# A change to a kernel

A Trainium2 kernel in Tile. Each change is traced through the code before it is run; then its result is given, and at the end why.

## The inputs

From the reference program:

~~~python
D_MODEL = 1024
BATCH = 1
SEQ = 1024
DEPTH = 1
RET_HEADS = 4
RET_DK = 256
RET_DV = 512
RET_CHUNK = 128
RET_QK_W = RET_HEADS * RET_DK
RET_V_W = RET_HEADS * RET_DV
ATT_GROUPS = ((128, 1), (512, 4), (2048, 16))
N_ATT_GROUPS = len(ATT_GROUPS)
ATT_HEADS_PER_GROUP = 4
ATT_HEAD_DIM = 128
ATT_GROUP_W = ATT_HEADS_PER_GROUP * ATT_HEAD_DIM
N_ATT_HEADS = N_ATT_GROUPS * ATT_HEADS_PER_GROUP
REL_BUCKETS = 32
REL_MAX_DIST = 2048
D_FF = 4 * D_MODEL
N_BRANCHES = 2
RMS_EPS = 1e-6
GN_EPS = 1e-5
ROPE_BASE = 10000.0
IN_SIZES = ([RET_QK_W, RET_QK_W, RET_V_W, RET_V_W]
            + [ATT_GROUP_W] * (3 * N_ATT_GROUPS)
            + [D_MODEL] * N_BRANCHES)
IN_COLS = sum(IN_SIZES)
IN_OFFSETS = [sum(IN_SIZES[:i + 1]) for i in range(len(IN_SIZES) - 1)]
kernel_name = "hybrid_retention_dilated_attn_block"
_drawn_inputs = setup_inputs
def setup_inputs(seed: int = 0) -> dict:
    key = jax.random.key(seed)
    ks = jax.random.split(key, 18)
    nrm = jax.random.normal
    f32 = jnp.float32
    return {
        "x": nrm(ks[0], (BATCH, SEQ, D_MODEL), f32),
        "c": nrm(ks[1], (BATCH, D_MODEL), f32),
        "w_ada": nrm(ks[2], (DEPTH, D_MODEL, 6 * D_MODEL), f32) * D_MODEL ** -0.5,
        "b_ada": nrm(ks[3], (DEPTH, 6 * D_MODEL), f32) * 0.02,
        "norm1_g": 1.0 + 0.02 * nrm(ks[4], (DEPTH, D_MODEL), f32),
        "w_in": nrm(ks[5], (DEPTH, D_MODEL, IN_COLS), f32) * D_MODEL ** -0.5,
        "rel_bias": nrm(ks[6], (REL_BUCKETS, N_ATT_HEADS), f32) * 0.5,
        "ret_gn_g": 1.0 + 0.02 * nrm(ks[7], (DEPTH, RET_V_W), f32),
        "ret_gn_b": 0.02 * nrm(ks[8], (DEPTH, RET_V_W), f32),
        "w_ret_out": nrm(ks[9], (DEPTH, RET_V_W, D_MODEL), f32) * RET_V_W ** -0.5,
        "w_att_out": nrm(ks[10], (DEPTH, ATT_GROUP_W, D_MODEL), f32) * ATT_GROUP_W ** -0.5,
        "w_o": nrm(ks[11], (DEPTH, D_MODEL, D_MODEL), f32) * D_MODEL ** -0.5,
        "norm2_g": 1.0 + 0.02 * nrm(ks[12], (DEPTH, D_MODEL), f32),
        "w_ff1": nrm(ks[13], (DEPTH, D_MODEL, D_FF), f32) * D_MODEL ** -0.5,
        "w_ff2": nrm(ks[14], (DEPTH, D_FF, D_MODEL), f32) * D_FF ** -0.5,
        "norm_f_g": 1.0 + 0.02 * nrm(ks[15], (D_MODEL,), f32),
    }
def setup_inputs(seed=0):
    import zlib
    import numpy as np
    out = dict(_drawn_inputs(seed))
    spreads = {}
    factors = {'norm1_g': 5.291,
     'ret_gn_g': 21.418,
     'ret_gn_b': 21.525,
     'norm2_g': 13.749,
     'norm_f_g': 21.063,
     'rel_bias': 14.762}
    for name, (base, spread) in spreads.items():
        noise = np.random.default_rng([zlib.crc32(name.encode()), seed]).standard_normal(out[name].shape)
        drawn = base * np.exp(spread * noise) if base else spread * noise
        out[name] = __import__('jax').numpy.asarray(drawn.astype(out[name].dtype))
    for name, factor in factors.items():
        out[name] = (out[name] * factor).astype(out[name].dtype)
    return out
~~~

## The kernel

This version passes the check below. Parts that the changes do not touch are left out, as marked.

~~~python
import itertools
import math
from contextlib import ExitStack
import numpy as np
import concourse.bass as bass
import concourse.tile as tile
from concourse import mybir
from concourse._compat import with_exitstack
F32 = mybir.dt.float32
F32R = mybir.dt.float32r
AF = mybir.ActivationFunctionType
ALU = mybir.AluOpType
AX = mybir.AxisListType
P = 128
D = 1024
S = 1024
NK = D // P
H = 4
C = 128
NC = S // C
# ... lines 21 to 33 left out
CS_ONE = 140
CS_MH = 141
CS_W = 149
# ... lines 37 to 42 left out
VC_W = 104
class Steps:
# ... lines 45 to 49 left out
        self.marks.append(sum(len(loads) for loads, _, _ in self.steps))
    def add(self, body, loads=(), manual=False):
        self.steps.append((list(loads), body, manual))
    def run(self, pre):
# ... lines 54 to 57 left out
        def issue(hold=None):
            state["hold"] = hold or state["hold"]
            while state["issued"] < min(state["hold"], state["used"] + self.depth):
                i = state["issued"]
                raw = self.pool.tile([P, 1024], F32, tag="raw", name=f"raw{i}")
                src = flat[i][0]
                nc.sync.dma_start(raw if len(src.shape) == 2 else raw.rearrange("p (a b) -> p a b", a=src.shape[1]), src)
                raws[i] = raw
                state["issued"] += 1
# ... lines 67 to 106 left out
def block_kernel(ctx, tc, io, stop=None, dbg=None):
    nc = tc.nc
    ctx.enter_context(tc.manual_schedule())
    def fv(t):
        return t.bitcast(F32)
    dram = ctx.enter_context(tc.tile_pool(name="dram", bufs=1, space=bass.MemoryType.DRAM))
    cst = ctx.enter_context(tc.tile_pool(name="cst", bufs=1))
    wraw = ctx.enter_context(tc.tile_pool(name="wraw", bufs=3))
    whl = ctx.enter_context(tc.tile_pool(name="whl", bufs=3))
# ... lines 116 to 127 left out
    def ps_s(name, shape=(P, 512)):
        return PS["p"].tile(list(shape), F32, tag="s", bufs=PS["n"], name=name)
    vec = cst.tile([P, VC_W], F32, name="vec")
    ct = cst.tile([P, CS_W], F32, name="ct")
    mods = cst.tile([P, 48], F32, name="mods")
    a1 = cst.tile([P, NK], F32, name="a1")
    a2 = cst.tile([P, NK], F32, name="a2")
    dsh = cst.tile([P, NK // 2], F32, name="dsh")
    pad = cst.tile([P, 2 * NK], F32, name="ng2")
    ng2 = pad[:, :NK]
    gnt = cst.tile([P, 64], F32, name="gnt")
    gnv = gnt[:, :32], gnt[:, 32:]
    ident = ct[:, CS_ID:CS_ID + P]
    ones = ct[:, CS_ONE:CS_ONE + 1]
    mhalf = ct[:, CS_MH:CS_MH + 8]
    SH1, SC1, G1, SH2, SC2, G2 = (8 * i for i in range(6))
    steps = Steps(nc, wraw, 3)
    def split_w(raw):
        hi = whl.tile([P, 1024], F32R, tag="wh", name=raw.name + "h")
        lo = whl.tile([P, 1024], F32R, tag="wl", name=raw.name + "l")
        nc.scalar.copy(hi, raw)
# ... lines 149 to 151 left out
    def mm3(outs, w, xs, first, last, skip=False):
        wh, wl = w
        for o, (xh, xl) in zip(outs, xs):
            nc.tensor.matmul(o, wl, xh, start=first, stop=False, skip_group_check=skip)
        for o, (xh, xl) in zip(outs, xs):
            nc.tensor.matmul(o, wh, xl, start=False, stop=False, skip_group_check=skip)
        for o, (xh, xl) in zip(outs, xs):
            nc.tensor.matmul(o, wh, xh, start=False, stop=last, skip_group_check=skip)
# ... lines 160 to 164 left out
    class Blocks:
# ... lines 166 to 170 left out
        def prep(self, *items):
            for q, n in items:
# ... lines 173 to 184 left out
                kind = self.slots.pop(0)
                t = self.place(kind, f"{self.name}w{q}{n}")
                nc.scalar.copy(t[:, :512], src)
# ... lines 188 to 195 left out
        def mm(self, q, n, ms=range(4)):
# ... lines 197 to 200 left out
            if ps[bank] is None:
                ps[bank] = ps_s(f"{self.name}p{q}{bank}")
# ... lines 203 to 206 left out
            if ms[-1] == 3 and self.kept(kind):
                self.slots.append(kind)
        def post(self, q, n):
            a, d, b, c = self.ps[q]
            if n == "11":
                self.t[q] = self.temps(f"{self.name}t{q}")
                nc.scalar.copy(self.t[q][0], a)
                return
            u, v = self.t[q]
            if n == "s1":
                nc.scalar.copy(v, d)
                self.held.add(q)
            elif n == "s2" and q in self.held:
# ... lines 220 to 222 left out
            elif n == "s2":
# ... lines 224 to 226 left out
            elif n == "12":
                self.out(q, "11", a)
            elif n == "22":
                self.out(q, "21", c, u)
            elif n == "s4":
                self.out(q, "12", u, d)
        def run(self, items, sums, before=lambda q, n: None, after=lambda q, n: None, ahead=()):
            items_ahead = lambda i: i + 1 < len(items) and items[i + 1][1] in ahead
            for i, (q, n) in enumerate(items):
                before(q, n)
                self.mm(q, n)
                if n in ahead:
                    self.post(q, n)
                while sums and len(self.slots) > 1:
                    self.prep(sums.pop(0))
                if not items_ahead(i):
                    self.flush()
                if n not in ahead and n != "s1":
# ... lines 245 to 248 left out
    cb = right0.tile([P, 1024], F32, name="cb")
    hpool_ctx = ExitStack()
    hpool = hpool_ctx.enter_context(tc.tile_pool(name="hpool", bufs=1))
    hh = [hpool.tile([P, S], F32R, name=f"hh{k}") for k in range(NK)]
    hl = [hpool.tile([P, S], F32R, name=f"hl{k}") for k in range(NK)]
    def halves(h, l):
        return [(h[:, :512], l[:, :512]), (h[:, 512:], l[:, 512:])]
    hx = [halves(hh[k], hl[k]) for k in range(NK)]
    decay = right0.tile([P, H * C], F32, name="decay")
    cs = right0.tile([P, 2, S], F32, name="cossin")
    x_ctx = ExitStack()
    xpool = x_ctx.enter_context(tc.tile_pool(name="xpool", bufs=1, reuse_waits="tile"))
    def x4(name, dt=F32):
        return xpool.tile([P, 1024], dt, tag="x", bufs=26, name=name)
    xt = [x4(f"xt{k}") for k in range(NK)]
    rb1 = x4("rb1")
    onehot = [x4("onehot0"), x4("onehot1")]
    rows = [x4("rows"), onehot[1][:, 384:]]
# ... lines 267 to 277 stand in the diff
        for b in range(nb):
            nc.tensor.matmul(ss[:, b:b + 1], acc[:, b * P:(b + 1) * P], ones, start=True, stop=True)
        if meanwhile:
            meanwhile()
        return rstd_of(ss[:, :nb], name, pool)
    def rstd_of(ss, name, pool):
        nb = ss.shape[1]
        rs = pool.tile([P, 8], F32, tag="rs", bufs=2, name=name + "rs")
        nc.vector.tensor_scalar(rs[:, :nb], ss, 1.0 / D, RMS_EPS, op0=ALU.mult, op1=ALU.add)
        nc.gpsimd.tensor_tensor(rs[:, :nb], rs[:, :nb], mhalf[:, :nb], op=ALU.pow)
        return rs
    def rstd_bcast(rs, b0, nb, name):
        rb = ps_s(name + "rb")
        for b in range(nb):
            nc.tensor.matmul(rb[:, b * P:(b + 1) * P], rs[:, b0 + b:b0 + b + 1].to_broadcast([P, P]),
                             ident, start=True, stop=True)
        return rb[:, :nb * P]
# ... lines 295 to 301 stand in the diff
    def startup(issue, prepare, limits):
        limits = iter(limits)
        first["release"] = lambda: issue(next(limits))
        crow, orow = x4("crow")[:1], x4("orow")[:1, :P]
# ... lines 306 to 350 stand in the diff
            nc.sync.dma_start(bias_d[g][a], src.to_broadcast([P, 384]))
    def mod1(k, parts=(SC1, SH1)):
        for i in parts:
            i += k
            t = early[i]
            nc.vector.scalar_tensor_tensor(t, t, 1.0, cb, op0=ALU.mult, op1=ALU.mult, accum_out=mods[:, i:i + 1])
    def mod_prep(i):
        def prep(raw):
            nc.vector.scalar_tensor_tensor(raw, raw, 1.0, cb, op0=ALU.mult, op1=ALU.mult,
                                           accum_out=mods[:, i:i + 1])
            nc.vector.tensor_add(mods[:, i:i + 1], mods[:, i:i + 1], vec[:, VC_BADA + i:VC_BADA + i + 1])
# ... lines 362 to 380 stand in the diff
        for i in ks:
            mm3(outs, wk(w, order[i]), hx[order[i]], i == 0, i == NK - 1)
    def proj_gen(ps, w):
        for k in range(NK):
            proj_mm(ps, w, [k])
            yield
    def at(gen, n, call):
        for i, _ in enumerate(gen):
            if i == n:
                call()
            yield
    def drain(gen):
        for _ in gen:
            pass
    def weave(main, n, fill, m, lag=0, rest=True):
        done = 0
        for i, _ in enumerate(main):
# ... lines 398 to 413 left out
    R_SMALL = {"sm": ([P, C], F32, 1), "kh": ([P, 2, P], F32R, 1), "kl": ([P, 2, P], F32R, 1), "smh": ([P, C], F32R, 2),
               "sml": ([P, C], F32R, 2)}
    def r_small(n, name):
        if n in R:
            return R.pop(n)
        shape, dt, bufs = R_SMALL[n]
        return R["p"].tile(shape, dt, tag=n, bufs=bufs, name=n + name)
    def j_tile(i):
        return R["p"].tile([P, 2, 4, C], F32R, tag="j", bufs=3, name=f"j{i}")
# ... lines 423 to 433 left out
    def copy_block():
        if copies:
            d, src, n, j = copies.pop(0)
            nc.sync.dma_start(d[n][j], io[src][WB[n], j])
            if n == "s3":
                quarter_sums(d, io[src], j)
# ... lines 440 to 453 left out
    def gn_signs():
        for i, v in enumerate((VC_GNG, VC_GNB)):
            nc.vector.tensor_copy(gnv[i][:, :16], vec[:, v:v + 16])
            nc.vector.tensor_scalar_mul(gnv[i][:, 16:], vec[:, v:v + 16], -1.0)
# ... lines 458 to 464 left out
    NG = H * NC
    qk_d = [dram.tile([P, 4, S], F32, name=f"qkd{h}") for h in range(H)]
    v_d = [dram.tile([P, NC, 2, DV], F32, name=f"vd{h}") for h in range(H)]
    def fetch_qk(i):
        h, c = divmod(i, NC)
        if i > 1:
            hd["qk", i] = R["p"].tile([P, 4, C], F32, tag="qk", bufs=4, name=f"qk{h}{c}")
            nc.sync.dma_start(hd["qk", i], qk_d[h][:, :, c * C:(c + 1) * C])
        elif i == 0:
            t = whl.tile([P, 1024], F32, tag="wl", name="qk01").rearrange("p (a b c) -> p a b c", a=2, b=4)
            for j in range(2):
                hd["qk", j] = t[:, j]
                nc.sync.dma_start(t[:, j], qk_d[0][:, :, j * C:(j + 1) * C])
    def fetch_v(i):
        h, c = divmod(i, NC)
# ... lines 480 to 488 left out
    def jit_qk(i):
        src = hd["qk", i]
        if i > 1:
            t = R.pop("j") if "j" in R else j_tile(i)
# ... lines 493 to 495 left out
        nc.scalar.copy(t[:, 0], src)
        nc.gpsimd.tensor_sub(t[:, 1], src, fv(t[:, 0]))
        hd["j", i] = t
    def s_kt(i):
        p = R["p"]
        g = i
        h, c = divmod(g, NC)
        t = hd["j", g]
        ps = ps_s(f"sT{h}{c}")
        for i in range(2):
            nc.tensor.matmul(ps[:, :2 * C], t[:, 0, 2 + i, :], t[:, :, i, :], start=i == 0, stop=False,
                             skip_group_check=True)
            nc.tensor.matmul(ps[:, :C], t[:, 1, 2 + i, :], t[:, 0, i, :], start=False, stop=i == 1,
                             skip_group_check=True)
        pk = ps_s(f"kT{h}{c}", (P, 2, P)) if c < NC - 1 else None
        if pk is not None:
# ... lines 512 to 514 left out
    def s_halves(g):
        h, c = divmod(g, NC)
        ps, pk = hd.pop(("sk", g))
        if pk is not None:
            kd = ct[:, CS_KDEC + h:CS_KDEC + h + 1]
# ... lines 520 to 524 left out
        nc.scalar.copy(sm, ps[:, :C])
        nc.vector.tensor_add(sm, sm, ps[:, C:2 * C])
        nc.vector.tensor_mul(sm, sm, decay[:, h * C:(h + 1) * C])
        hd["s", g] = (smh, sml)
        def rest():
            nc.scalar.copy(smh, sm)
            return lambda: nc.vector.tensor_sub(sml, sm, fv(smh))
        return rest
    def on_T(h, c):
        po = ps_s(f"oT{h}{c}", (P, 4, P))
        on = hd["o", h, c]
        if c == 0:
            hd["on", h] = [etile(f"on{h}{e}") for e in range(4)]
        for e in range(4):
            nc.tensor.transpose(po[:, e, :], on[:, e * P:(e + 1) * P], ident)
        for e in range(4):
            nc.scalar.copy(hd["on", h][e][:, c * C:(c + 1) * C], po[:, e, :])
# ... lines 542 to 556 left out
    def norm_bias(g):
        h, c = divmod(g, NC)
# ... lines 559 to 562 left out
    def normed(g):
        h, c = divmod(g, NC)
        po, _, gr = hd["o", h, c]
        nb = hd.pop("nb")
        on = R["p"].tile([P, DV], F32, tag="on", bufs=2, name=f"onm{h}{c}")
        nc.scalar.activation(on, po, AF.Identity, scale=gr, bias=nb)
        hd["o", h, c] = on
    def silu(h, e):
        hd["srg", h, e] = etile(f"srg{h}{e}")
        nc.scalar.activation(hd["srg", h, e], flat(hd["rgp"]), AF.Silu)
    def chunk(h, c, ahead, w=None):
        p = R["p"]
        g = NC * h + c
# ... lines 576 to 579 left out
        if g == 2:
            first["release"]()
# ... lines 582 to 586 left out
        if c % 4 == 0:
            if g > 0:
                silu(*divmod(g // 4 - 1, 2))
            hd["rgw"] = hd.pop("w")
            hd["rgp"] = ps_mm(f"rg{h}{c}")
        ks = ((0, 1, 2, 3), (4, 5), (6,), (7,))[c] if g < 4 else range(2 * (c % 4), 2 * (c % 4) + 2)
        early = int(c % 4 > 0)
# ... lines 594 to 601 left out
        elif g + 2 < NG:
# ... lines 603 to 607 left out
        if c < NC - 1:
# ... lines 609 to 612 left out
        gates(ks[:early])
        if c == 0:
            nc.vector.tensor_copy(flat(st), flat(kv))
        elif c < NC - 1:
            nc.vector.scalar_tensor_tensor(flat(st), flat(st), float(GAMMA[h] ** C), flat(kv),
# ... lines 618 to 624 left out
        po = ps_s(f"o{h}{c}")
# ... lines 626 to 630 left out
        if c < NC - 1:
            nc.scalar.copy(flat(sh), flat(kv if c == 0 else st))
# ... lines 633 to 636 left out
        if c % 4 == 0:
            gates(ks[early if g else 2:])
        if g > 1:
            on_T(*divmod(g - 2, NC))
        if c % 4:
            gates(ks[early:])
# ... lines 643 to 647 left out
        nc.vector.tensor_add(gr, ba[:, 1:2], ct[:, CS_EPS + h:CS_EPS + h + 1])
        nc.gpsimd.tensor_tensor(gr, gr, mhalf[:, 0:1], op=ALU.pow)
        hd["o", h, c] = po, ba, gr
        if low:
            low()
        if c < NC - 1:
            nc.vector.tensor_sub(flat(sl), flat(st), fv(flat(sh)))
        ahead(2)
        if gated:
            u_gated(h - 1, c - 2)
        if g == 0:
            jit_qk(g + 2)
        if g == NG - 1:
            norm_bias(g)
            normed(g)
            silu(h, 1)
    def wsplit(ap):
        return ap, split_w
    va_d = [dram.tile([S, 512], F32, name=f"vad{g}") for g in range(3)]
    aq_d = {(p, g, a): dram.tile([P, S], F32, name=f"aqd{p}{g}{a}") for p in range(2) for g in range(3) for a in range(2)}
    h12_d = [dram.tile([P, 2, 512], F32, name=f"h12d{m}") for m in range(4)]
    av = {}
# ... lines 670 to 686 stand in the diff
                t = x4(f"avo{g}{c}")
# ... lines 688 to 711 stand in the diff
                        if k + 2 < NK:
                            mod1(k + 2)
                    elif k + 2 < NK:
                        mod1(k + 2, (SC1,))
                        h1_low(k + 1)
                        mod1(k + 2, (SH1,))
                    else:
# ... lines 719 to 725 stand in the diff
                    for g in range(3):
                        nc.sync.dma_start(brow_d[g], bias_cut(rows, g)[:12])
                    avb_load(0)
                    avb_load(1)
                    for j in range(2):
                        avb_fetch(4, j)
                if k == 5:
                    for j in range(2):
                        avb_sum(j, "s1")
                    avb_load(2)
                    avb_load(3)
                if k == NK - 1:
                    for m in range(4):
                        nc.sync.dma_start(h12_d[m][:, 0], fv(hh[2 * m][:, 512:]))
                        nc.sync.dma_start(h12_d[m][:, 1], fv(hl[2 * m][:, 512:]))
                    sh = mods[:, SH1:SH1 + NK].rearrange("p (m j) -> p m j", j=2)
                    nc.vector.tensor_sub(dsh1, sh[:, :, 0], sh[:, :, 1])
        return body
    XA = {}
    for m in range(4):
        XA["11", m] = hh[2 * m][:, :512], hl[2 * m][:, :512]
        XA["21", m] = hh[2 * m + 1][:, :512], hl[2 * m + 1][:, :512]
        XA["22", m] = hh[2 * m + 1][:, 512:], hl[2 * m + 1][:, 512:]
        XA["t4", m] = hh[2 * m][:, 512:], hl[2 * m][:, 512:]
    def sums_of_h(name):
        low = None
        for m in range(4):
            k = 2 * m + 1
            e, o = xt[2 * m], xt[k]
            e0, e1, o0, o1 = e[:, :512], e[:, 512:], o[:, :512], o[:, 512:]
            sh = mods[:, SH1 + k:SH1 + k + 1]
# ... lines 757 to 759 left out
            elif name == "t3":
                r = e1
                nc.vector.scalar_tensor_tensor(r, e1, dsh1[:, m:m + 1], o1, op0=ALU.add, op1=ALU.subtract)
            elif name == "t2":
# ... lines 764 to 768 left out
            if name != "t4":
                t = x4(f"xa{name}{m}", F32R)
# ... lines 771 to 774 left out
            nc.scalar.copy(hi, r)
# ... lines 776 to 778 left out
    ABW = io["w_av"]
    def avb_tile(n, part, name):
        if n in (2, 4, 6) or n > 11:
            return x4(name, F32R)
        return whl.tile([P, 1024], F32R, tag="w" + part, name=name)
    def avb_load(m):
        AB["w", m] = x4(f"abr{m}")
# ... lines 786 to 799 left out
    def avb_fetch(i, j):
        n = ABSEQ[i]
        raw = AB["w", i, j] = cs[:, j] if n == "s3" else x4(f"abr{n}{j}")
# ... lines 803 to 805 left out
    def avb_split(m, j=None):
        n = m if j is None else 2 * m + j
        sign = 1.0 if j is None else float(VPLAN[ABSEQ[m]][1])
        if j is not None and ABSEQ[m] in ("s1", "s2", "s4"):
            raw = AB["s", j]
        else:
            raw = AB.pop(("w", m) if j is None else ("w", m, j))
        hi, lo = avb_tile(n, "h", f"abh{n}"), avb_tile(n, "l", f"abl{n}")
        nc.scalar.activation(hi, raw, AF.Copy, scale=sign)
# ... lines 815 to 819 left out
        if j is not None and ABSEQ[m] in ("s1", "s2"):
            avb_sum(j, {"s1": "s2", "s2": "s4"}[ABSEQ[m]])
    def avb_mm(i, m):
# ... lines 823 to 830 left out
        for p in range(4):
            if m == 0 and i > 0:
                avb_post(i - 1, p)
            if new and m == 0:
                AB["ps", bank, p] = ps_s(f"av{bank}{p}")
            xh, xl = (z[:, p * P:p * P + P] for z in XA[x, m])
            mm3([AB["ps", bank, p]], (xh, xl), [(wh, wl)], new and m == 0, m == 3, True)
    def avb_post(i, p):
        n = ABSEQ[i]
        ps = AB["ps", VPLAN[n][2], p]
        if n == "11":
            AB["r", p] = x4(f"abr{p}")
        r1, r2 = (AB["r", p][:, 512 * j:512 * j + 512] for j in range(2))
        if n in ("11", "s2"):
            nc.scalar.copy(r1, ps)
# ... lines 846 to 851 left out
        elif n == "s3":
            nc.vector.tensor_sub(r2, r2, ps)
        elif n == "22":
# ... lines 855 to 859 left out
        nc.sync.dma_start(va_d[int(blk[0])][c * C:(c + 1) * C], r1 if n == "s4" else r2)
    def av_blocks(ahead):
        def tables():
            nc.sync.dma_start(cs, io["cossin"])
            nc.sync.dma_start(decay, io["decay"])
# ... lines 865 to 897 left out
        src = io[{"g": "w_gate2", "a": "w_aq", "s": "w_rg2"}.get(pair[0]) or f"w_r{pair[1]}"]
# ... lines 899 to 902 left out
            r = wraw.tile([P, 1024], F32, tag="raw", name=f"wa{q}{part}")
        nc.sync.dma_start(r, src[2 * i + part - 1])
        BA.raw[q, part] = r
    def a_place(kind, name):
        return x4(name, F32R) if kind == "x" else whl.tile([P, 1024], F32R, tag=kind, name=name)
# ... lines 908 to 942 left out
    def rotate(q):
        _, t, h = PAIRS[q]
        u, v = BA.t[q]
        for hf in range(2):
            hs = slice(512 * hf, 512 * hf + 512)
# ... lines 948 to 958 left out
    def queries_keys(ahead):
# ... lines 960 to 970 left out
        def after(q, n):
# ... lines 972 to 984 left out
            if n == ORDER[-1] and PAIRS[q][0] == "r":
                while turns:
                    drain(turns.pop())
# ... lines 988 to 994 left out
        while turns:
            drain(turns.pop())
# ... lines 997 to 1010 left out
        lo, hi, sign = V["w", i, j], v_place(i, "h", j), float(VPLAN[VSEQ[i][1]][1])
        nc.scalar.activation(hi, fv(lo), AF.Copy, scale=sign)
# ... lines 1013 to 1015 left out
        lo, hi, sign = V.pop(("low", i, j))
# ... lines 1017 to 1032 left out
        ps = V["ps", VPLAN[n][2], p]
# ... lines 1034 to 1046 left out
            t = wraw.tile([P, 2, DV], F32R, tag="raw", name=f"vo{i}{p}")
# ... lines 1048 to 1125 left out
    A = {}
# ... lines 1127 to 1195 left out
        hi, lo = ring(f"kh{pair}{g}{a}"), ring(f"kl{pair}{g}{a}")
        src, h_, l_ = by_blocks(ps, g), shaped(hi, g), shaped(lo, g)
# ... lines 1198 to 1200 left out
    def scores_gen(pair, g, a):
# ... lines 1202 to 1205 left out
        for bank in SB[g]:
            ps = ps_s(f"sc{pair}{g}{a}{bank[0]}")
            col = 0
# ... lines 1209 to 1330 left out
    PT = {
# ... lines 1332 to 1339 left out
        for i, (q, half, k) in enumerate(bank):
# ... lines 1341 to 1347 left out
    def pv_mm(g, a, bank, pt, acc, seen):
        ph, pl = pt
        runs = []
        for i, (q, half, k) in enumerate(bank):
# ... lines 1352 to 1355 left out
        for i, q, k, n in runs:
# ... lines 1357 to 1360 left out
            first = bk not in seen
# ... lines 1362 to 1402 left out
    def weave_pv(main, n, pair, *groups):
        parts, waits = sum(4 * len(PT[g]) for g in groups), 2 * len(groups) + 1
        heavy = max(1.0, (parts - waits) / max(1, n - waits))
        total = parts + waits * (heavy - 1)
        done = share = 0
        for wait in pv(pair, *groups):
# ... lines 1409 to 1489 left out
        ps = ps_mm("gate9")
# ... lines 1491 to 1515 left out
    def k4_mm(ps, w, f, xs, ks=range(4)):
# ... lines 1517 to 1549 left out
        src = y_d[:, YB.index(b)] if b in YB else yt_d[b]
# ... lines 1551 to 1588 left out
        lo, hi = Q["w", i, s], r_place(i, "h", s)
# ... lines 1590 to 1598 left out
        hi, lo = Q["w", i, p // 2]
# ... lines 1600 to 1603 left out
        ps = Q["ps", RPLAN[n][2], p]
# ... lines 1605 to 1625 left out
    def r_final(blk, p):
        i, hf = 2 * p + int(blk[0]) - 1, int(blk[1]) - 1
        hs = slice(512 * hf, 512 * hf + 512)
        m, ga = G[1, i][:, hs], Q["ga", blk, p // 2][:, p % 2]
        if blk == "21":
            nc.vector.scalar_tensor_tensor(ga, Q["ps", "a", p], -1.0, ga, op0=ALU.mult, op1=ALU.mult)
# ... lines 1632 to 1691 left out
    def x1_load(f, src=None):
# ... lines 1693 to 1695 left out
    def norm_acc(x, f, key, pool):
# ... lines 1697 to 1701 left out
        else:
            sq = pool.tile([P, 512], F32, tag="nsq", bufs=2, name=f"sq{key}{f}")[:, :n]
            nc.scalar.activation(sq, x, AF.Square)
            (nc.vector if f == 7 else nc.gpsimd).tensor_add(G["acc", key], G["acc", key], sq)
    def wo_step(hf, f):
        def body(w):
# ... lines 1708 to 1716 left out
            hs = slice(512 * hf, 512 * hf + 512)
# ... lines 1718 to 1743 left out
            nc.vector.scalar_tensor_tensor(t, t, a2[:, k:k + 1], G["rb"], op0=ALU.mult, op1=ALU.mult)
# ... lines 1745 to 1765 left out
            t = wraw.tile([P, 1024], F32, tag="raw", name=f"w1r{q}{part}")
# ... lines 1767 to 1769 left out
        BF.raw[q, part] = t
# ... lines 1771 to 1814 left out
    def x_split(name, m, src, pool, tag, bufs, k=None):
# ... lines 1816 to 1825 left out
        nc.scalar.activation(hi, src, AF.Identity, bias=sh)
# ... lines 1827 to 1832 left out
            nc.vector.scalar_tensor_tensor(t, t, a2[:, k:k + 1], G["rb"], op0=ALU.mult, op1=ALU.mult)
# ... lines 1834 to 1904 left out
        for part in (1, 2):
# ... lines 1906 to 1967 left out
        lo = B["x", i, j]
        hi = G["p"].tile([P, S], F32R, tag="g1", bufs=8, name=f"b{i}{j}h")
# ... lines 1970 to 1988 left out
        hi, lo = mh(f"w2h{i}{p}"), mh(f"w2l{i}{p}")
        b_split(hi, lo, src)
        B["w", i, p] = hi, lo
    def b_mm(i, p):
        c, n = SEQ[i]
        bank = PLAN[n][1]
        if n in ("11", "s1", "12"):
            B["ps", bank, p] = ps_s(f"f2{bank}{i}{p}")
        ps, (wh, wl) = B["ps", bank, p], B["w", i, p]
# ... lines 1998 to 2000 left out
    def b_post(i, p):
# ... lines 2002 to 2004 left out
        g = mods[:, G2 + f:G2 + f + 1] if sign > 0 else ng2[:, f:f + 1]
        nc.vector.scalar_tensor_tensor(x, B["ps", bank, p], g, x, op0=ALU.mult, op1=ALU.add)
    def second_ahead(n):
        if n == "11":
            nc.vector.tensor_scalar_mul(ng2, mods[:, G2:G2 + NK], -1.0)
            b_load(0)
            b_raw(0, "21", 0)
        elif n == "s1":
# ... lines 2013 to 2016 left out
        elif n == "s3":
# ... lines 2018 to 2020 left out
        elif n == "12":
            for p in range(4):
                b_w(1, p)
        elif n == "22":
            b_load(1)
    def ff2_blocks(ahead):
        for i, (c, n) in enumerate(SEQ):
# ... lines 2028 to 2037 left out
            if i == len(SEQ) - 2:
                first["release"]()
            for p in range(4):
# ... lines 2041 to 2045 left out
                if B["post"]:
                    b_post(*B["post"].pop())
                B["post"].append((i, p))
                if i == len(SEQ) - 1 and p == 1:
                    b_flush()
                    ahead(1)
        b_flush()
        b_post(*B["post"].pop())
    def a_prep(t):
        def prep(raw):
            hi, lo = b_tiles(f"a{t}")
            nc.scalar.copy(hi, raw)
# ... lines 2058 to 2060 left out
    def ff2(c, j):
        def body(w):
            xs = [halves(*M["a", 4 * c + k]) for k in range(4)]
            for f in range(2):
                i = 2 * j + f
                ps = [ps_s(f"f2{c}{i}{hf}") for hf in range(2)]
                k4_mm(ps, w, f, xs)
                for hf in range(2):
                    x = G["x1", i][:, 512 * hf:512 * hf + 512]
                    nc.vector.scalar_tensor_tensor(x, ps[hf], mods[:, G2 + i:G2 + i + 1], x, op0=ALU.mult, op1=ALU.add)
# ... lines 2071 to 2073 left out
    def last_prep(j):
        def prep(raw):
            for f in range(2):
                src = raw[:, 512 * f:512 * f + 512]
                hi, lo = mh(f"wlh{j}{f}"), mh(f"wll{j}{f}")
                nc.scalar.copy(hi, src)
# ... lines 2080 to 2082 left out
    def ff2_last(r, j):
        t0, n = RUNS[r]
        hs = slice(t0, t0 + n)
        def body():
            for i in (2 * j, 2 * j + 1):
                ps = ps_s(f"f2l{r}{i}")[:, :n]
                for k in range(4):
                    hi, lo = M["a", nff - 4 + k]
                    mm3([ps], wk(WL[i], k), [(hi[:, hs], lo[:, hs])], k == 0, k == 3)
                x = G["x1", i][:, hs]
                nc.vector.scalar_tensor_tensor(x, ps, mods[:, G2 + i:G2 + i + 1], x, op0=ALU.mult, op1=ALU.add)
# ... lines 2094 to 2111 left out
    def fin_rows(r):
        G["rs", r] = rstd_rows(G["acc", f"nf{r}"], f"nf{r}", G["mp"])
    def fin_bcast(r):
        G["rb", r] = rstd_bcast(G["rs", r], 0, RUNS[r][1] // P, f"nf{r}")
    def fin_out(r, tiles):
        t0, n = RUNS[r]
        hs = slice(t0, t0 + n)
        for i in tiles:
# ... lines 2120 to 2122 left out
            nc.vector.scalar_tensor_tensor(o[:, i % 2, :], G["x1", i][:, hs], vec[:, VC_NF + i:VC_NF + i + 1],
                                           G["rb", r], op0=ALU.mult, op1=ALU.mult)
            if i % 2 == 1:
                nc.sync.dma_start(io["out"][i - 1:i + 1].rearrange("f p t -> p f t")[:, :, hs], o)
# ... lines 2127 to 2132 left out
        return t.rearrange("p (f t) -> p f t", f=2)
    nff = DFF // P
    steps.add(ff1, manual=True)
    steps.add(ff2_blocks, manual=True)
    behind = []
    for c in range(2 * NS, 7):
        for j in range(4):
            steps.add(ff2(c, j), [wsplit(io["w_ff2"][4 * (c - 2 * NS) + j])] + behind)
            behind = [(a_d[4 * c + 4 + j], a_prep(4 * c + 4 + j))]
    for r in range(3):
        for j in range(4):
            steps.add(ff2_last(r, j), behind + [(io["w_ff2"][28 - 8 * NS + j], last_prep(j))] if r == 0 else [])
            behind = []
    steps.run(startup)
    mh_ctx.close()
    gate_ctx.close()
    right_ctx.close()
    PS["ctx"].close()
# ... lines 2151 to 2156 stand in the diff
    return np.ascontiguousarray(t).reshape(n // P, P, -1)
def _k4(w):
    k = w.shape[0]
    t = w.reshape(k // 512, 4, P, 4, 2, P).transpose(0, 3, 2, 4, 1, 5)
    return np.ascontiguousarray(t).reshape(k // 512 * 4, P, 1024)
def _quads(w):
    k = w.shape[0]
    t = w.reshape(k // 1024, 4, 2, P, 2, 2, 2, P).transpose(0, 6, 2, 4, 3, 5, 1, 7)
    return np.ascontiguousarray(t).reshape(-1, P, 1024)
def _blocks(w):
    t = _quads(w).reshape(2, 4, 2, P, 1024).transpose(1, 3, 0, 2, 4)
    return np.ascontiguousarray(t.reshape(4, P, 4, 1024).transpose(0, 2, 1, 3))
def _vblocks(w):
    t = w.reshape(4, 2, P, 2, 2, 512).transpose(4, 1, 2, 3, 0, 5)
    return np.ascontiguousarray(t.reshape(4, P, 4, 1024).transpose(0, 2, 1, 3))
def _vcols(w, width):
    n = w.shape[1] // width
    kk = 1024 // width
    t = w.reshape(NK // kk, kk, P, n, width).transpose(3, 0, 2, 1, 4)
    return np.ascontiguousarray(t).reshape(n * (NK // kk), P, 1024)
def _vec(v):
    return np.asarray(v).reshape(-1, P).T
def _constants():
    f = np.float32
    half = 128
    inv = (f(10000.0) ** (-np.arange(half, dtype=f) / f(half))).astype(f)
    ang = inv[:, None] * np.arange(S, dtype=f)[None, :]
    cossin = np.stack([np.cos(ang), np.sin(ang)], axis=1).astype(f)
    cst = np.zeros((P, CS_W), f)
    decay = np.zeros((P, H * C), f)
    cst[:, CS_ID:CS_ID + P] = np.eye(P, dtype=f)
    i = np.arange(C, dtype=np.float64)
    for h in range(H):
        lg = math.log(GAMMA[h])
        decay[:, h * C:(h + 1) * C] = \
            np.where(i[None, :] >= i[:, None], np.exp(-lg * (i[:, None] + 1)), 0.0) / 16.0
        cst[:, CS_KDEC + h] = np.exp(lg * (C - 1 - i)) / 16.0
        cst[:, CS_EPS + h] = GN_EPS * np.exp(-2 * lg * (i + 1))
    cst[:, CS_ONE] = 1.0
    cst[:, CS_MH:CS_MH + 8] = -0.5
    def bucket(d):
        large = 16 + (np.log(np.maximum(d, 1).astype(f) / f(16)) / f(math.log(2048 / 16)) * f(16)).astype(np.int32)
        return np.where(d < 16, d, np.minimum(large, 31))
    onehot = np.zeros((33, 3, 384), f)
    y = np.arange(384)
    m = 255 - y
    for g, (win, dil) in enumerate(GROUPS):
        if g < 2:
            ok, dist = (m >= 0) & (m <= 128), np.clip(m, 0, 128) * dil
        else:
            ok, dist = (m >= 0) & (m <= 127) & (m % 2 == 0), np.clip(m, 0, 127) // 2 * dil
        onehot[bucket(dist), g, y] = 1.0
        onehot[32, g, ~ok] = NEG
    return {"cossin": cossin, "cst": cst, "decay": decay, "onehot": onehot.reshape(33, -1)}
def pack(x, c, w_ada, b_ada, norm1_g, w_in, rel_bias, ret_gn_g, ret_gn_b,
         w_ret_out, w_att_out, w_o, norm2_g, w_ff1, w_ff2, norm_f_g):
    A = np.asarray
    w = A(w_in)[0]
    att = w[:, 6144:10752].reshape(1024, 3, 3, 512)
    rg = w[:, 4096:6144].reshape(1024, 4, 512)
    gates = lambda js: np.concatenate([w[:, 10752 + P * j:10752 + P * j + P] for j in js], axis=1)
# ... lines 2218 to 2225 stand in the diff
        "rel_bias": A(rel_bias),
        "w_rq": _pairs(w[:, 0:1024]),
        "w_rk": _pairs(w[:, 1024:2048]),
        "w_rv": _vblocks(w[:, 2048:4096]),
        "w_rg": _cols(rg[:, :, :256].reshape(1024, 1024)),
        "w_rg2": _pairs(rg[:, :, 256:].reshape(1024, 1024)),
        "w_aq": _pairs(att[:, :, 0].reshape(1024, 1536)),
        "w_ak": _cols(att[:, :, 1].reshape(1024, 1536)),
        "w_av": _vcols(att[:, :, 2].reshape(1024, 1536), 512),
        "w_gate": _cols(gates(i for c in COVER for i in c)),
        "w_gate2": _pairs(gates(GATES)),
        "w_ret_out": _blocks(A(w_ret_out)[0]),
        "w_att_out": _k4(A(w_att_out)[0]),
        "w_o": _cols(A(w_o)[0]),
        "w_ff1": _pairs(A(w_ff1)[0]),
        "w_ff2": _k4(A(w_ff2)[0, 3072:]),
        "w_ff2s": _quads(A(w_ff2)[0, :3072]),
    }
    a.update(_constants())
    return a
def kernel(**inputs):
# ... lines 2247 to 2250 left out
    arrays, io = {}, {}
    for name, a in packed.items():
        arrays[f"in_{name}_dram"] = a
        io[name] = nc.dram_tensor(f"in_{name}_dram", a.shape, mybir.dt.from_np(a.dtype), kind="ExternalInput").ap()
    io["out"] = nc.dram_tensor("out_0_dram", (NK, P, S), F32, kind="ExternalOutput").ap()
    with tile.TileContext(nc) as tc:
        block_kernel(tc, io)
    r = _run(nc, [arrays], core_ids=[0])
    out = r.results[0]["out_0_dram"].reshape(D, S)
    return np.ascontiguousarray(out.T).reshape(1, S, D)
~~~

## The check

Each version is built for the chip and then run in the instruction-level simulator with its race detector on. The run must end, and the outputs must be finite and agree with the reference within bounds. A version can fail by a data race, a semaphore race, a deadlock, NaN or inf, wrong values, a read of memory that it has not written, or a refusal by the build. The simulator fills memory that was never written with NaN and refuses most reads of bytes that still belong to an earlier tile. Tile gives a tile its slot at its first write; tiles of one tag take their slots in the order in which the code first writes them, while other ready work may be reordered; a deadlock over slots is found when the kernel is built. The race detector takes semaphore waits and drains, with what follows from them, as order. Queue order serves between TensorE's matmuls and transposes, except in the row-tile case below; on another engine it does not order a compute instruction's write after an earlier compute instruction's read, whatever the distance. It also counts as data races, when nothing orders them, two engines on one PSUM bank and 32-partition quadrant, reads included; two matmuls from different row tiles of one tiling mode into one bank and quadrant; and two Pool instructions in which different Q7 cores both read or both write the same 16 partitions, the cores being counted from each operand's start partition. A wait on an engine's compute instruction covers its earlier compute instructions. Most reads of SBUF or PSUM bytes last written under another tensor's name are refused, padding included.

## Change 1, to the kernel above

~~~diff
--- before.py
+++ after.py
@@ -267,11 +267,14 @@
     brow_d = [dram.tile([12, 384], F32, name=f"browd{g}") for g in range(3)]
     bias_d = [[dram.tile([P, 384], F32, name=f"biasd{g}_{a}") for a in range(4)] for g in range(3)]
     early = {}
-    def early_load(k):
-        for i in (SC1 + k, SH1 + k):
+    def early_load(k, parts=(SC1, SH1)):
+        for i in parts:
+            i += k
             early[i] = x4(f"em{i}")
             nc.sync.dma_start(early[i], io["w_ada"][i])
-        nc.sync.dma_start(xt[k], io["xT"][k])
+    def xt_load(k, j):
+        hs = slice(512 * j, 512 * j + 512)
+        nc.sync.dma_start(xt[k][:, hs], io["xT"][k][:, hs])
     def rstd_rows(acc, name, pool, meanwhile=None):
         nb = acc.shape[1] // P
         ss = ps_s(name + "ss")
@@ -295,7 +298,7 @@
     bs1 = xpool.tile([P, NK], F32, name="bs1")
     rel = xpool.tile([P, 12], F32, name="rel")
     dsh1 = xpool.tile([P, NK // 2], F32, name="dsh1")
-    ss1 = xpool.tile([P, NK], F32, name="ss1")
+    ccol = xpool.tile([P, NK], F32, name="ccol")
     first = {"lows": []}
     def bias_cut(t, g):
         return t[0][:, 384 * g:384 * g + 384] if g < 2 else t[1][:, :384]
@@ -306,45 +309,66 @@
         nc.vector.memset(rel[32:33], 1.0)
         nc.vector.memset(orow, 1.0)
         nc.sync.dma_start(crow, io["c"])
-        xn = [x4(f"xn{b}") for b in range(NC)]
-        for b in range(NC):
-            nc.sync.dma_start(xn[b], io["x"][b])
-            if b == 1:
-                nc.sync.dma_start(rel[:32], io["rel_bias"])
-                for g in range(3):
-                    nc.sync.dma_start(bias_cut(onehot, g)[:33], io["onehot"][:, 384 * g:384 * g + 384])
-            if b == 4:
-                nc.sync.dma_start(ct, io["cst"])
-                nc.sync.dma_start(vec, io["vec"])
+        for t, src in ((ccol, "ccol"), (ct, "cst"), (vec, "vec"), (rel[:32], "rel_bias")):
+            nc.sync.dma_start(t, io[src])
+        for g in range(3):
+            nc.sync.dma_start(bias_cut(onehot, g)[:33], io["onehot"][:, 384 * g:384 * g + 384])
+        first["sq"] = [x4(f"n1sq{i}") for i in range(NK // 2)]
+        early_load(0, (SC1,))
         for k in range(NK):
+            xt_load(k, 0)
+        early_load(0, (SH1,))
+        issue(1)
+        for k in range(NK):
+            xt_load(k, 1)
+        for k in range(1, NK):
             early_load(k)
-            if k in (0, 1, 3):
-                issue((k + 3) // 2)
+            if k in (2, 4):
+                issue(k // 2 + 1)
         for j in range(2):
             pc = ps_s(f"pc{j}")
             nc.tensor.matmul(pc, orow, crow[:, j * 512:(j + 1) * 512], start=True, stop=True)
             nc.scalar.activation(cb[:, j * 512:(j + 1) * 512], pc, AF.Silu)
-        for b in range(NC):
-            nc.scalar.activation(xn[b], xn[b], AF.Square, accum_out=ss1[:, b:b + 1])
+        nc.scalar.activation(ccol, ccol, AF.Silu)
+        mod1(0, (SC1,))
+        pb = [ps_s(f"pb{g}")[:12, :384] for g in range(3)]
         for g in range(3):
-            bias_rows(g)
-        rs = rstd_of(ss1, "n1", xpool)
-        mod1(0)
+            nc.tensor.matmul(pb[g], rel[:33], bias_cut(onehot, g)[:33], start=True, stop=True)
+        warm = xpool.tile([P, NK], F32, name="warm")
+        nc.gpsimd.tensor_tensor(warm, ones.to_broadcast([P, NK]), mhalf, op=ALU.pow)
+        for k in range(NK):
+            x_square(k, 0)
+            if k % 2:
+                x_sum(k // 2, 0)
         nc.vector.tensor_scalar_add(bs1, vec[:, VC_BADA + SC1:VC_BADA + SC1 + NK], 1.0)
-        h1_mods(0)
-        first["rb"] = [rstd_bcast(rs, 4 * j, 4, f"n1{j}") for j in range(2)]
+        h1_a(0)
+        rs = rstd_of(first["ss", 0], "n1", xpool)
+        for g in range(3):
+            nc.scalar.copy(bias_cut(rows, g)[:12], pb[g])
         prepare(1)
-        for j in range(2):
-            h1_scale(0, j)
-        mod1(1, (SC1,))
-        h1_low(0)
-        first["lows"].pop(0)()
-        mod1(1, (SH1,))
-    def bias_rows(g):
-        ps = ps_s(f"pb{g}")[:12, :384]
-        nc.tensor.matmul(ps, rel[:33], bias_cut(onehot, g)[:33], start=True, stop=True)
-        r = bias_cut(rows, g)[:12]
-        nc.scalar.copy(r, ps)
+        first["rb"] = [rstd_bcast(rs, 0, 4, "n10")]
+        mod1(0, (SH1,))
+        h1_sh(0)
+        for k in range(4):
+            x_square(k, 1)
+        h1_scale(0, 0)
+        x_sum(0, 1)
+        h1_low(0, 0)
+    def x_square(k, j):
+        nc.scalar.activation(first["sq"][k // 2][:, 512 * (k % 2):512 * (k % 2) + 512],
+                             xt[k][:, 512 * j:512 * j + 512], AF.Square)
+    def x_sum(i, j):
+        t = first["sq"][i]
+        nc.vector.tensor_add(t[:, :512], t[:, :512], t[:, 512:])
+        if i == 0:
+            first["ss", j] = ps_s(f"n1{j}ss")[:, :4]
+        for b in range(4):
+            nc.tensor.matmul(first["ss", j][:, b:b + 1], t[:, b * P:b * P + P], ones, start=i == b == 0,
+                             stop=i == NK // 2 - 1, skip_group_check=True)
+    def mod_rows(i, col):
+        for j in range(NK):
+            nc.tensor.matmul(first["md"][:, col:col + 1], early[i][:, j * P:j * P + P], ccol[:, j:j + 1],
+                             start=j == 0, stop=j == NK - 1)
     def bias_out(g):
         for a in range(4):
             src = brow_d[g][4 * g + a:4 * g + a + 1]
@@ -362,19 +386,26 @@
         return prep
     def mod_load(i):
         return io["w_ada"][i], mod_prep(i)
-    def h1_mods(k):
+    def h1_sh(k):
         sh = mods[:, SH1 + k:SH1 + k + 1]
         nc.vector.tensor_add(sh, sh, vec[:, VC_BADA + SH1 + k:VC_BADA + SH1 + k + 1])
+    def h1_a(k):
         nc.vector.scalar_tensor_tensor(a1[:, k:k + 1], mods[:, SC1 + k:SC1 + k + 1], bs1[:, k:k + 1],
                                        vec[:, VC_N1 + k:VC_N1 + k + 1], op0=ALU.add, op1=ALU.mult)
+    def h1_mods(k):
+        h1_sh(k)
+        h1_a(k)
+    def half(j):
+        return slice(0, S) if j is None else slice(512 * j, 512 * j + 512)
     def h1_scale(k, j=None):
-        ts = slice(0, S) if j is None else slice(512 * j, 512 * j + 512)
+        ts = half(j)
         t = xt[k][:, ts]
         nc.vector.scalar_tensor_tensor(t, t, a1[:, k:k + 1], rb1 if j is None else first["rb"][j],
                                        op0=ALU.mult, op1=ALU.mult)
         nc.scalar.activation(hh[k][:, ts], t, AF.Identity, bias=mods[:, SH1 + k:SH1 + k + 1])
-    def h1_low(k):
-        nc.vector.scalar_tensor_tensor(hl[k], xt[k], mods[:, SH1 + k:SH1 + k + 1], fv(hh[k]),
+    def h1_low(k, j=None):
+        ts = half(j)
+        nc.vector.scalar_tensor_tensor(hl[k][:, ts], xt[k][:, ts], mods[:, SH1 + k:SH1 + k + 1], fv(hh[k][:, ts]),
                                        op0=ALU.add, op1=ALU.subtract)
     def proj_mm(ps, w, ks=range(NK), order=range(NK)):
         outs = ps if isinstance(ps, list) else [ps[:, 0, :], ps[:, 1, :]]
@@ -670,17 +701,12 @@
     def av_k(g, k, w):
         ws = slice((k % 2) * 512, (k % 2) * 512 + 512)
         if k == 0:
-            av[g] = [ps_s(f"av{g}{c}") for c in range(NC)]
-        if g == 0:
-            parts = ((hh, 0), (hl, 0), (hh, 1)) if k == 0 else ((hh, 1), (hh, 0), (hl, 0))
-            groups = (parts[:1], parts[1:2], parts[2:]) if k == 0 else (parts[:2], parts[2:])
-        else:
-            parts = ((hh, 1), (hh, 0), (hl, 0))
-            groups = (parts,)
-        for group in groups:
+            return av_start(g, w)
+        parts = ((hh, 1), (hh, 0), (hl, 0))
+        for group in (parts[:2], parts[2:]):
             for c in range(NC):
                 for x, j in group:
-                    nc.tensor.matmul(av[g][c], x[k][:, c * C:(c + 1) * C], w[j][:, ws], start=k == 0 and (x, j) == parts[0],
+                    nc.tensor.matmul(av[g][c], x[k][:, c * C:(c + 1) * C], w[j][:, ws], start=False,
                                      stop=k == NK - 1 and (x, j) == parts[2], skip_group_check=True)
         for c in range(NC) if k == NK - 1 else ():
             if c % 2 == 0:
@@ -688,24 +714,59 @@
             o = t[:, DV * (c % 2):DV * (c % 2) + DV]
             nc.scalar.copy(o, av[g][c])
             nc.sync.dma_start(va_d[g][c * C:(c + 1) * C], o)
+    def av_start(g, w):
+        av[g] = []
+        def part(half, x, j):
+            if len(av[g]) == 4 * half:
+                av[g] += [ps_s(f"av{g}{4 * half + c}") for c in range(4)]
+            for c in range(4 * half, 4 * half + 4):
+                nc.tensor.matmul(av[g][c], x[0][:, c * C:(c + 1) * C], w[j][:, :512], start=(x, j) == (hh, 0), stop=False,
+                                 skip_group_check=True)
+        part(0, hh, 0)
+        for k in range(4, NK):
+            x_square(k, 1)
+        x_sum(1, 1)
+        part(0, hl, 0)
+        first["lows"].pop(0)()
+        x_sum(2, 1)
+        part(0, hh, 1)
+        x_sum(3, 1)
+        rs = rstd_of(first["ss", 1], "n1", xpool)
+        first["md"] = ps_s("md")
+        mod_rows(SC1 + 1, 1)
+        first["rb"].append(rstd_bcast(rs, 0, 4, "n11"))
+        mod_rows(SH1 + 1, 0)
+        for j, rb in enumerate(first["rb"]):
+            nc.scalar.copy(rb1[:, 512 * j:512 * j + 512], rb)
+        h1_scale(0, 1)
+        nc.vector.tensor_copy(mods[:, SH1:SH1 + 2 * NK].rearrange("p (a b) -> p a b", b=NK)[:, :, 1], first["md"][:, :2])
+        h1_mods(1)
+        h1_low(0, 1)
+        for x, j in ((hh, 0), (hl, 0), (hh, 1)):
+            part(1, x, j)
     def split_first(raw):
         hi = whl.tile([P, 1024], F32R, tag="wh", name=raw.name + "h")
         lo = whl.tile([P, 1024], F32R, tag="wl", name=raw.name + "l")
-        nc.scalar.copy(hi, raw)
-        first["lows"].append(lambda: nc.vector.tensor_sub(lo, raw, fv(hi)))
+        for j in (None,) if "split" in first else (0, 1):
+            ts = half(j)
+            nc.scalar.copy(hi[:, ts], raw[:, ts])
+            first["lows"].append(lambda ts=ts: nc.vector.tensor_sub(lo[:, ts], raw[:, ts], fv(hi[:, ts])))
+        first["split"] = True
         return hi, lo
     split_first.weight = True
     def av_first(kk):
         def body(ahead, w):
             for k in (2 * kk, 2 * kk + 1):
                 if k == 0:
-                    for j, rb in enumerate(first["rb"]):
-                        nc.scalar.copy(rb1[:, 512 * j:512 * j + 512], rb)
-                if k % 2 == 0:
+                    av_k(0, k, w)
+                elif k % 2 == 0:
                     ahead(1)
                 if k + 1 < NK:
-                    h1_mods(k + 1)
+                    if k > 0:
+                        h1_mods(k + 1)
                     h1_scale(k + 1)
+                    if k == 0:
+                        ahead(1)
                     if first["lows"]:
                         first["lows"].pop(0)()
                         h1_low(k + 1)
@@ -719,7 +780,8 @@
                         h1_low(k + 1)
                 if k in (6, 7):
                     avb_split(k - 6)
-                av_k(0, k, w)
+                if k > 0:
+                    av_k(0, k, w)
                 if k == 3:
                     first["release"]()
                 if k == 4:
@@ -2151,6 +2213,8 @@
 def _cols(w):
     k, n = w.shape
     return np.ascontiguousarray(w.reshape(k // P, P, n // P, P).transpose(2, 1, 0, 3)).reshape(n // P, P, -1)
+def _rows(t):
+    return t.reshape(P, NK, P).transpose(2, 1, 0).reshape(P, D)
 def _pairs(w):
     k, n = w.shape
     t = w.reshape(k // 256, 2, P, n // 256, 2, P).transpose(3, 4, 2, 1, 0, 5)
@@ -2218,8 +2282,9 @@
     a = {
         "xT": np.ascontiguousarray(A(x)[0].T).reshape(NK, P, S),
         "c": A(c).reshape(1, D),
-        "x": A(x)[0].reshape(NC, P, D),
-        "w_ada": np.ascontiguousarray(A(w_ada)[0].T).reshape(48, P, D),
+        "ccol": np.ascontiguousarray(A(c).reshape(NK, P).T),
+        "w_ada": np.ascontiguousarray([_rows(t) if i in (1, 9) else t for i, t in
+                                       enumerate(A(w_ada)[0].T.reshape(48, P, D))]),
         "vec": np.ascontiguousarray(np.concatenate(
             [_vec(A(norm1_g)[0]), _vec(A(norm2_g)[0]), _vec(A(norm_f_g)), _vec(A(b_ada)[0]),
              _vec(A(ret_gn_g)[0]), _vec(A(ret_gn_b)[0])], axis=1)),
~~~

### Trace

1. Hunks in order.
- `early_load` takes `parts`; new `xt_load(k, j)` loads half of `xt[k]`. Tag "x", bufs=26.
- `ss1` becomes `ccol` [P, 8].
- `startup`: the eight `xn` tiles go; four `sq` tiles of tag "x" arrive; loads reordered; `pb` PSUM tiles, `warm` on GpSimd; `x_square`, `x_sum` (PSUM `ss`), `mod_rows` (PSUM `md`).
- `h1_mods` split into `h1_sh` and `h1_a`; `h1_low` works by halves.
- `av_k`: k == 0 goes to `av_start`; later matmuls use `start=False`.
- `av_start`: eight `av` banks in two halves, plus `md`, `ss1`, `rb1` banks.
- `split_first`: first weight split by halves, two `lows`.
- `av_first`: order for k == 0 changed.
- `pack`: `_rows`, `ccol`, w_ada tiles 1 and 9 rearranged; `io["x"]` dropped.

2. Layout of `mod_rows`. `early[i]` for i = 1 (SH1+1) and 9 (SC1+1). t[o, d] with d = j·128+p; `reshape(P, NK, P).transpose(2, 1, 0)` gives [p, j, o]. lhsT `early[i][:, jP:jP+P]` is [p, o], rhs `ccol[:, j]` is silu(c[j·128+p]), since `c.reshape(NK, P).T` is [p, j]. The sum over j is the right dot product. `mod1(k + 2)` starts at k = 2 and `mod1(0)` uses tiles 0 and 8, so tiles 1 and 9 are not used in the old layout.

3. Written-bits on `md`. Group one writes column 1 with `start=j == 0`; group two's start clears the bank's bits, not its data. The Trainium skill, "PSUM — Partial Sum Buffer", states that only bits are cleared and old data stays readable. Column 1 is complete by then. The copy target `mods[:, 0:16]` viewed (a=2, b=8) at b=1 is columns 1 and 9: column 0 of `md` goes to SH1+1, column 1 to SC1+1. These match.

4. Written-bits on `ss`. `start=i == b == 0` is true only for the first matmul. For i = 0, b = 1..3 the bits are clear, so these overwrite; i = 1..3 accumulate in disjoint columns. That is the permitted idiom. `rstd_of` takes nb = 4, `rstd_bcast(rs, 0, 4)` gives 512 columns. Tag "rs" bufs=2 holds two tiles.

5. Reuse of `sq` for half 1. `x_square(k, 1)` for k = 0..3 overwrites `sq[0]`, `sq[1]` after the half-0 sums; same tiles, tracked dependencies. `x_sum(0, 1)` follows squares 0, 1; `x_sum(1, 1)` needs 2, 3; `x_sum(2, 1)`, `x_sum(3, 1)` follow k = 4..7 in `av_start`. Are squares taken before scaling in place? `h1_scale(0, 0)` touches columns :512 after all half-0 squares; `h1_scale(0, 1)` and `h1_scale(1)` come after all half-1 squares. Correct.

6. `lows`. `prepare(1)` appends two entries, ts bound by default argument. The first (`lo[:, :512]`) is popped before `part(0, hh, 1)`, which reads `w[1][:, :512]`. The second is popped in `av_first` at k = 0, after `ahead(1)` has appended a third; it writes `lo[:, 512:]` before `av_k(0, 1)`. The third is popped at k = 1, before k = 2. At k = 2 `ahead(1)` adds one and it is popped at once; likewise 4. Each `lo` is written before its read.

7. PSUM slots, tag "s". `av_k` already held eight `av` tiles; the value of `PS["n"]` is left out, but 8 banks cap it at 8. Startup: `pc0`, `pc1`, `pb0..2`, `ss0`, `rb0`, `ss(1)`; `pc`, `pb`, `ss0` are released by readers that need nothing later. In `av_start`: live are `rb0`, `ss(1)`, `av0..3`, `md`, `rb1`: eight at most, and `ss(1)` is freed by `rstd_of`. `av4..7` then need `ss(1)`, `rb0`, `rb1`, `md`, whose last readers (the `rb1` copies, `h1_scale(0, 1)`, the `mods` copy) come earlier and depend on no `av` tile. No cycle. ScalarE copy and VectorE both read bank `rb1`; Tile serializes a same-bank pair of two engines.

8. Tag "x" slots, in order of first write in the code: `orow`, `crow`, `onehot0`, `onehot1` (4); `em8` (5); `xt0..7` (13); `em0` (14); `early_load` k = 1..7 adds 14 (28); `sq0..3` (32); `rows` (33); `rb1` (34). There are 26 slots.
The sq tiles are created early, but slots go at the first write, which is `x_square` after all loads.

9. Which earlier tiles can be freed without `sq`? `crow`, `orow` after the `pc` matmuls. `onehot0` after `pb0`, `pb1`. `em8` after `mod1(0, (SC1,))`. `onehot1` holds `rows[1]` and lives to k = 4. `em0` is read by `mod1(0, (SH1,))`, which the code places on VectorE after the `x_sum` adds and `rstd_of`. `em1`, `em9` are read by `mod_rows` on TensorE, after the `ss` matmuls. Four early releases therefore give capacity for 30 first writes: the 28 above, `sq0`, `sq1`. `sq2` is number 31.

10. Can `sq2` obtain a slot? `sq0`, `sq1` stay live for half 1, read by `x_sum(0, 1)` and `x_sum(1, 1)`. `xt` tiles live long. The kernel runs under `tc.manual_schedule()`. In program order on VectorE, `x_sum(2, 0)` needs `sq2` and stands before `mod1(0, (SH1,))`, which would free `em0`: a cycle. If ready work may be moved up: `mod1(0, SH1)` frees `em0`, and `mod1(k + 2)` on `em2..7`, `em10..15` needs only `cb`, which frees twelve more. Then no cycle remains.

11. The alternative reading, slots in order of the `tile()` calls: `xt` 8, `rb1`, `onehot` 2, `rows`, `crow`, `orow` (14), `sq` 4 (18), then 16 `em` tiles (34); the last eight wait for `crow`, `orow`, `onehot0`, `em8`, `em0` and later releases, with `issue` for weight 2 at k = 2 fitting ahead. That order would fit, and the early creation of `first["sq"]` suits it, but slots are given at the first write. Test against the passing code: `orow`, `crow`, 8 `xn`, 2 `onehot` (12), then 24 loads (36), `rows` (37), `rb1` (38). The `xn` squares need no new slot and free 8; with `crow`, `orow`, `onehot0` that makes 37, and `mod1(0)` frees two more. The passing code fits in strict program order. The new code does not: 30 against a need of 31 before the VectorE stream can advance.

12. Remaining places. `warm`: GpSimd, SBUF operands, reads `ct` after its load; each core uses its own partitions. Its GpSimd neighbour is the `rs` pow, reading `mhalf` with the same cores. `bs1` is written before `h1_a(0)`; `rb1` is filled before `h1_scale(1)`. `ccol` is loaded, then activated in place before `mod_rows`. The N=1 float32 matmuls have the form of `rstd_rows`. `av` groups start at (hh, 0) per bank and stop at k = 7.

13. Weighing. Values, written-bits and PSUM slots close. The open fault is the tag "x" count of steps 8 to 11: `sq2` needs a slot whose release, in program order, lies behind `sq2` itself. Under a manual schedule that is a slot cycle, met at build, ahead of any run. It dissolves only if `mod1` work is moved ahead of `x_sum(2, 0)`, which reordering of ready work could do. The forecast leans to a deadlock over slots.

Verdict before the run: it deadlocks (chance of passing: 40 in 100).

### Result

The version deadlocked.

~~~text
DeadlockException: Deadlock detected!
Tile raw3_608 (needed by I-609, InstDMACopy from kernel.py::64) is waiting for a slot of tag 'raw' of pool 'wraw' (bufs=3); all of that tag's slots are held by raw0_297, raw1_315, raw2_325.
Tile n1sq2_283 (needed by I-370, InstActivation from kernel.py::358) is waiting for a slot of tag 'x' of pool 'xpool' (bufs=26); all of that tag's slots are held by em0_295, em10_311, em11_317, em12_321, em13_327, em14_331, em15_335, em1_309, em2_313, em3_319, em4_323, em5_329, em6_333, em7_337, em9_307, n1sq0_281, n1sq1_282, onehot1_117, xt0_107, xt1_108, xt2_109, xt3_110, xt4_111, xt5_112, xt6_113, xt7_114.
If the tiles on a line above must be live at the same time, raise bufs= for their tag or give some of them another tag.
  line 2321, in kernel: with tile.TileContext(nc) as tc:
~~~

## Trying a fix

Steps 8 to 10 found it: `n1sq2` needs tag 'x' slot 31 while 26 tiles, `em0` to `em7` and `em9` to `em15` among them, hold all slots. The repair must write the `n1sq` tiles and `rows` before the last six `early_load` tiles; `raw3` only queues behind.

~~~diff
--- before.py
+++ after.py
@@ -322,5 +322,5 @@
         for k in range(NK):
             xt_load(k, 1)
-        for k in range(1, NK):
+        for k in range(1, 5):
             early_load(k)
             if k in (2, 4):
@@ -349,4 +349,6 @@
         first["rb"] = [rstd_bcast(rs, 0, 4, "n10")]
         mod1(0, (SH1,))
+        for k in (5, 6):
+            early_load(k)
         h1_sh(0)
         for k in range(4):
@@ -737,4 +739,5 @@
         first["rb"].append(rstd_bcast(rs, 0, 4, "n11"))
         mod_rows(SH1 + 1, 0)
+        early_load(7)
         for j, rb in enumerate(first["rb"]):
             nc.scalar.copy(rb1[:, 512 * j:512 * j + 512], rb)
~~~

First writes through `sq3` now number 26, and `rows` is 27 with four early releases. `em0` makes capacity 31 for `em5`, `em13`, `em6`, `em14`. Before `early_load(7)`, four `sq` tiles, `em9` and `em1` add six, so `rb1` at 34 fits under 37. The three weight loads stay ahead. The PSUM count is exactly full at `av7`, and later faults that the deadlock hid remain the main risk. Chance of passing: 82 in 100.

The patched version passed the check.

The pass agrees with the slot count: the build, where the deadlock was found, now completes. The patched version was not run on a chip. The patch cures the fault for the check and keeps the whole change, giving up only the early code position of six loads. "must write" is too strong: delaying the last four, from `k = 6`, puts `rows` at 29 of 30. That `raw3` only queues behind, and the `av7` count, rest on left-out lines.

## Why change 1 failed

The rule is the check's: a tile takes its slot at its first write, and the tiles of one tag are first written in code order. A tile over the count therefore needs a release that does not stand behind its own first write or anything that waits for it. Before the change, the squares ran in place on `xn`, needed no new slot, and freed eight slots before `rows` and `rb1` were written.

On a chip. The build stops while the instructions are being ordered, so no program exists and nothing reaches a chip.

The trace in hindsight. Steps 8 to 10 decided it and hold: the count, the early releases, and the cycle through `x_sum(2, 0)` and `mod1(0, (SH1,))` in code order.

Step 7 is false in one clause: it says that `pb` and `ss0` are released by readers that need nothing later. The readers of `pb` are the copies into `rows`, the 33rd first write of tag "x" in the failing version, and that slot needs three releases beyond the early four, all of them later in the code; the reader of `ss0` waits for `x_sum(2, 0)`, which needs `sq2`.

Step 2 says that `mod1(k + 2)` starts at `k = 2`. That is true only of the index passed: the first call is made at `k = 0`, with the argument 2, and tiles 1 and 9 are still not touched by it.

Step 11 says that the passing code fits in strict program order. That holds engine by engine, not over the whole code: `rows` is first written in `bias_rows(0)`, and `onehot0`, whose release it needs as number 37, is last read by the matmul of `bias_rows(1)`. That matmul is on TensorE and does not wait for the ScalarE copy into `rows`.

The result settles the doubt of steps 10 and 13: the `mod1` work was not moved ahead to free the slots. It also discards the `tile()`-order reading in step 11. Step 6 rested on the left-out `ahead` and `prepare`, step 7 on the left-out `PS["n"]`, and step 10 on a guess about `tc.manual_schedule()`. The patched version keeps those lines and passes the check.

To carry over. When a change adds tiles to a shared tag or hoists loads of that tag, number the first writes in code order against `bufs` plus the releases that need no new slot. At each tile over that count, check whether the release that it needs stands behind that tile's first write or anything that waits for it.
